# Start-up of the trunk: order of the first loads and of the high/low splits, and the first two xBC projection units on the tensor engine

A Trainium2 kernel in raw Bass, reviewed for correctness before it was run.

## The reference

~~~python
import math
import jax, jax.numpy as jnp
from jax import lax
import numpy as np
D_MODEL = 1024
BATCH = 1
SEQ = 512
DEPTH = 2
CHUNK = 64
Q_BLOCK = 128
EPS = 1e-6
ROPE_THETA = 10000.0
CONV_DIM = D_MODEL
CONV_W = 3
SSD_HEADS = 16
SSD_HEAD_DIM = 64
SSD_DIM = SSD_HEADS * SSD_HEAD_DIM
SSD_GROUPS = 2
SSD_STATE = 64
SSD_CONV_W = 4
SSD_CONV_DIM = SSD_DIM + 2 * SSD_GROUPS * SSD_STATE
IN_EVEN = 3 * CONV_DIM + SSD_DIM + SSD_CONV_DIM + SSD_HEADS
MIX_EVEN = CONV_DIM + SSD_DIM
DIFF_HEADS = 8
DIFF_HEAD_DIM = 64
D_FF = 2816
N_EXPERTS = 8
TOP_K = 2
MOE_BLOCK = 128
N_EVEN = (DEPTH + 1) // 2
N_ODD = DEPTH // 2
kernel_name = "hybrid_conv_ssd_diffattn_moe_trunk"
def rmsnorm(x, g):
    xf = x.astype(jnp.float32)
    xf = xf * lax.rsqrt(jnp.mean(xf * xf, axis=-1, keepdims=True) + EPS)
    return (xf * g.astype(jnp.float32)).astype(x.dtype)
def causal_dwconv(x, w):
    k, c = w.shape
    return lax.conv_general_dilated(
        x, w.astype(x.dtype)[:, None, :], window_strides=(1,), padding=[(k - 1, 0)],
        dimension_numbers=("NWC", "WIO", "NWC"), feature_group_count=c)
def swiglu(x, w_gate, w_up, w_down):
    return (jax.nn.silu(x @ w_gate) * (x @ w_up)) @ w_down
def ssd_scan(x, dt, a, bm, cm):
    b, s, g, r, p = x.shape
    n = bm.shape[-1]
    nc = s // CHUNK
    x = x.reshape(b, nc, CHUNK, g, r, p)
    dt = dt.reshape(b, nc, CHUNK, g, r)
    bm = bm.reshape(b, nc, CHUNK, g, n)
    cm = cm.reshape(b, nc, CHUNK, g, n)
    xdt = x * dt[..., None]
    a_cs = jnp.cumsum(jnp.moveaxis(dt * a, 2, -1), axis=-1)
    idx = jnp.arange(CHUNK)
    tri = idx[:, None] >= idx[None, :]
    seg = a_cs[..., :, None] - a_cs[..., None, :]
    decay = jnp.exp(jnp.where(tri, seg, -jnp.inf))
    cb = jnp.einsum("bclgn,bcsgn->bcgls", cm, bm)
    y_diag = jnp.einsum("bcgrls,bcsgrp->bclgrp", cb[:, :, :, None] * decay, xdt)
    decay_states = jnp.exp(a_cs[..., -1:] - a_cs)
    xw = xdt * jnp.moveaxis(decay_states, -1, 2)[..., None]
    states = jnp.einsum("bclgn,bclgrp->bcgrpn", bm, xw)
    chunk_decay = jnp.exp(a_cs[..., -1])
    def step(h, inp):
        st, dec = inp
        return h * dec[..., None, None] + st, h
    h0 = jnp.zeros((b, g, r, p, n), x.dtype)
    _, prev = lax.scan(step, h0, (jnp.moveaxis(states, 1, 0), jnp.moveaxis(chunk_decay, 1, 0)))
    prev = jnp.moveaxis(prev, 0, 1)
    y_off = jnp.einsum("bclgn,bcgrpn->bclgrp", cm, prev) * jnp.moveaxis(jnp.exp(a_cs), -1, 2)[..., None]
    return (y_diag + y_off).reshape(b, s, g, r, p)
def conv_ssd_mixer(h, w_in, conv_w, ssd_conv_w, ssd_conv_b, dt_bias, a_log, d_skip, ssd_norm_g, w_out):
    b, s, _ = h.shape
    proj = h @ w_in
    cuts = np.cumsum([CONV_DIM, CONV_DIM, CONV_DIM, SSD_DIM, SSD_CONV_DIM]).tolist()
    bg, cg, hv, z, xbc, dt_raw = jnp.split(proj, cuts, axis=-1)
    y_a = bg * causal_dwconv(cg * hv, conv_w)
    xbc = jax.nn.silu(causal_dwconv(xbc, ssd_conv_w) + ssd_conv_b.astype(xbc.dtype))
    xs, bm, cm = jnp.split(xbc, [SSD_DIM, SSD_DIM + SSD_GROUPS * SSD_STATE], axis=-1)
    r = SSD_HEADS // SSD_GROUPS
    f32 = jnp.float32
    dt = jax.nn.softplus(dt_raw.astype(f32) + dt_bias.astype(f32))
    a = -jnp.exp(a_log.astype(f32))
    xs5 = xs.astype(f32).reshape(b, s, SSD_GROUPS, r, SSD_HEAD_DIM)
    y = ssd_scan(xs5, dt.reshape(b, s, SSD_GROUPS, r), a.reshape(SSD_GROUPS, r),
                 bm.astype(f32).reshape(b, s, SSD_GROUPS, SSD_STATE),
                 cm.astype(f32).reshape(b, s, SSD_GROUPS, SSD_STATE))
    y = y + d_skip.astype(f32).reshape(SSD_GROUPS, r)[:, :, None] * xs5
    y = y.reshape(b, s, SSD_DIM) * jax.nn.silu(z.astype(f32))
    yg = y.reshape(b, s, SSD_GROUPS, SSD_DIM // SSD_GROUPS)
    yg = yg * lax.rsqrt(jnp.mean(yg * yg, axis=-1, keepdims=True) + EPS)
    y_b = (yg.reshape(b, s, SSD_DIM) * ssd_norm_g.astype(f32)).astype(h.dtype)
    return jnp.concatenate([y_a, y_b], axis=-1) @ w_out
def rope_tables(seq):
    inv = 1.0 / (ROPE_THETA ** (jnp.arange(0, DIFF_HEAD_DIM, 2, dtype=jnp.float32) / DIFF_HEAD_DIM))
    ang = jnp.arange(seq, dtype=jnp.float32)[:, None] * inv[None, :]
    return jnp.cos(ang), jnp.sin(ang)
def apply_rope(x, cos, sin):
    xf = x.astype(jnp.float32)
    half = xf.shape[-1] // 2
    x1, x2 = xf[..., :half], xf[..., half:]
    c, s_ = cos[None, :, None, :], sin[None, :, None, :]
    return jnp.concatenate([x1 * c - x2 * s_, x2 * c + x1 * s_], axis=-1).astype(x.dtype)
def diff_attention(h, w_qkv, q_norm, k_norm, lam_q1, lam_k1, lam_q2, lam_k2, sub_norm, w_o, lambda_init, cos, sin):
    b, s, _ = h.shape
    q, k, v = jnp.split(h @ w_qkv, 3, axis=-1)
    q = apply_rope(rmsnorm(q.reshape(b, s, 2 * DIFF_HEADS, DIFF_HEAD_DIM), q_norm), cos, sin)
    k = apply_rope(rmsnorm(k.reshape(b, s, 2 * DIFF_HEADS, DIFF_HEAD_DIM), k_norm), cos, sin)
    v = v.reshape(b, s, DIFF_HEADS, 2 * DIFF_HEAD_DIM)
    q = jnp.transpose(q, (0, 2, 1, 3))
    k = jnp.transpose(k, (0, 2, 1, 3))
    v = jnp.transpose(v, (0, 2, 1, 3))
    f32 = jnp.float32
    lam = (jnp.exp(jnp.sum(lam_q1.astype(f32) * lam_k1.astype(f32)))
           - jnp.exp(jnp.sum(lam_q2.astype(f32) * lam_k2.astype(f32))) + lambda_init)
    scale = 1.0 / math.sqrt(DIFF_HEAD_DIM)
    outs = []
    for q0 in range(0, s, Q_BLOCK):
        q1 = q0 + Q_BLOCK
        qb, kb, vb = q[:, :, q0:q1], k[:, :, :q1], v[:, :, :q1]
        sc = jnp.einsum("bhqd,bhkd->bhqk", qb, kb).astype(f32) * scale
        qpos = jnp.arange(q0, q1)
        kpos = jnp.arange(q1)
        mask = (kpos[None, :] // CHUNK) <= (qpos[:, None] // CHUNK)
        p = jax.nn.softmax(jnp.where(mask, sc, -jnp.inf), axis=-1)
        p = p.reshape(b, DIFF_HEADS, 2, Q_BLOCK, q1)
        a = p[:, :, 0] - lam * p[:, :, 1]
        outs.append(jnp.einsum("bhqk,bhkd->bhqd", a.astype(v.dtype), vb))
    o = jnp.concatenate(outs, axis=2)
    o = rmsnorm(o, sub_norm) * (1.0 - lambda_init)
    o = jnp.transpose(o, (0, 2, 1, 3)).reshape(b, s, DIFF_HEADS * 2 * DIFF_HEAD_DIM)
    return o @ w_o
def moe_swiglu(h, w_router, w_gate_e, w_up_e, w_down_e):
    b, s, d = h.shape
    t = b * s
    xf = h.reshape(t, d)
    logits = (xf @ w_router).astype(jnp.float32)
    top_logit, top_idx = lax.top_k(logits, TOP_K)
    gates = jax.nn.softmax(top_logit, axis=-1)
    flat_e = top_idx.reshape(-1)
    flat_tok = jnp.repeat(jnp.arange(t, dtype=jnp.int32), TOP_K)
    flat_g = gates.reshape(-1)
    order = jnp.argsort(flat_e)
    se, st, sg = flat_e[order], flat_tok[order], flat_g[order]
    counts = jnp.bincount(flat_e, length=N_EXPERTS)
    starts = jnp.cumsum(counts) - counts
    padded = (counts + MOE_BLOCK - 1) // MOE_BLOCK * MOE_BLOCK
    pends = jnp.cumsum(padded)
    pstarts = pends - padded
    n_assign = t * TOP_K
    dest = pstarts[se] + (jnp.arange(n_assign) - starts[se])
    cap = n_assign + N_EXPERTS * MOE_BLOCK
    n_blocks = cap // MOE_BLOCK
    slot_tok = jnp.full((cap,), t, jnp.int32).at[dest].set(st)
    slot_gate = jnp.zeros((cap,), jnp.float32).at[dest].set(sg)
    block_e = jnp.minimum(jnp.searchsorted(pends, jnp.arange(n_blocks) * MOE_BLOCK, side="right"), N_EXPERTS - 1)
    xpad = jnp.concatenate([xf, jnp.zeros((1, d), xf.dtype)], axis=0)
    xb = xpad[slot_tok].reshape(n_blocks, MOE_BLOCK, d)
    def expert_block(args):
        xblk, e = args
        return swiglu(xblk, w_gate_e[e], w_up_e[e], w_down_e[e])
    yb = lax.map(expert_block, (xb, block_e)).reshape(cap, d)
    out = jnp.zeros((t + 1, d), jnp.float32).at[slot_tok].add(yb.astype(jnp.float32) * slot_gate[:, None])
    return out[:t].astype(h.dtype).reshape(b, s, d)
def setup_inputs(seed: int = 0) -> dict:
    key = jax.random.key(seed)
    ks = iter(jax.random.split(key, 48))
    f32 = jnp.float32
    def normal(shape, scale):
        return jax.random.normal(next(ks), shape, f32) * scale
    def gain(shape):
        return 1.0 + normal(shape, 0.02)
    D, F, E = D_MODEL, D_FF, N_EXPERTS
    dt0 = jnp.exp(jax.random.uniform(next(ks), (N_EVEN, SSD_HEADS), f32) * (math.log(0.1) - math.log(0.001)) + math.log(0.001))
    inp = {
        "x": normal((BATCH, SEQ, D), 1.0),
        "even_norm_mix": gain((N_EVEN, D)),
        "even_w_in": normal((N_EVEN, D, IN_EVEN), D ** -0.5),
        "even_conv_w": normal((N_EVEN, CONV_W, CONV_DIM), CONV_W ** -0.5),
        "ssd_conv_w": normal((N_EVEN, SSD_CONV_W, SSD_CONV_DIM), SSD_CONV_W ** -0.5),
        "ssd_conv_b": normal((N_EVEN, SSD_CONV_DIM), 0.02),
        "ssd_dt_bias": dt0 + jnp.log(-jnp.expm1(-dt0)),
        "ssd_a_log": jnp.log(jax.random.uniform(next(ks), (N_EVEN, SSD_HEADS), f32, 1.0, 16.0)),
        "ssd_d": gain((N_EVEN, SSD_HEADS)),
        "ssd_norm_g": gain((N_EVEN, SSD_DIM)),
        "even_w_out": normal((N_EVEN, MIX_EVEN, D), MIX_EVEN ** -0.5),
        "even_norm_ffn": gain((N_EVEN, D)),
        "ffn_w_gate": normal((N_EVEN, D, F), D ** -0.5),
        "ffn_w_up": normal((N_EVEN, D, F), D ** -0.5),
        "ffn_w_down": normal((N_EVEN, F, D), F ** -0.5),
        "odd_norm_mix": gain((N_ODD, D)),
        "attn_w_qkv": normal((N_ODD, D, 3 * D), D ** -0.5),
        "attn_q_norm": gain((N_ODD, DIFF_HEAD_DIM)),
        "attn_k_norm": gain((N_ODD, DIFF_HEAD_DIM)),
        "attn_lambda_q1": normal((N_ODD, DIFF_HEAD_DIM), 0.1),
        "attn_lambda_k1": normal((N_ODD, DIFF_HEAD_DIM), 0.1),
        "attn_lambda_q2": normal((N_ODD, DIFF_HEAD_DIM), 0.1),
        "attn_lambda_k2": normal((N_ODD, DIFF_HEAD_DIM), 0.1),
        "attn_sub_norm": gain((N_ODD, 2 * DIFF_HEAD_DIM)),
        "attn_w_o": normal((N_ODD, D, D), D ** -0.5),
        "odd_norm_ffn": gain((N_ODD, D)),
        "moe_w_router": normal((N_ODD, D, E), D ** -0.5),
        "moe_w_gate": normal((N_ODD, E, D, F), D ** -0.5),
        "moe_w_up": normal((N_ODD, E, D, F), D ** -0.5),
        "moe_w_down": normal((N_ODD, E, F, D), F ** -0.5),
    }
    return inp
def reference(x, even_norm_mix, even_w_in, even_conv_w, ssd_conv_w, ssd_conv_b, ssd_dt_bias, ssd_a_log,
              ssd_d, ssd_norm_g, even_w_out, even_norm_ffn, ffn_w_gate, ffn_w_up, ffn_w_down,
              odd_norm_mix, attn_w_qkv, attn_q_norm, attn_k_norm, attn_lambda_q1, attn_lambda_k1,
              attn_lambda_q2, attn_lambda_k2, attn_sub_norm, attn_w_o, odd_norm_ffn,
              moe_w_router, moe_w_gate, moe_w_up, moe_w_down):
    cos, sin = rope_tables(x.shape[1])
    for layer in range(DEPTH):
        i = layer // 2
        if layer % 2 == 0:
            h = rmsnorm(x, even_norm_mix[i])
            x = x + conv_ssd_mixer(h, even_w_in[i], even_conv_w[i], ssd_conv_w[i], ssd_conv_b[i],
                                   ssd_dt_bias[i], ssd_a_log[i], ssd_d[i], ssd_norm_g[i], even_w_out[i])
            h = rmsnorm(x, even_norm_ffn[i])
            x = x + swiglu(h, ffn_w_gate[i], ffn_w_up[i], ffn_w_down[i])
        else:
            lambda_init = 0.8 - 0.6 * math.exp(-0.3 * layer)
            h = rmsnorm(x, odd_norm_mix[i])
            x = x + diff_attention(h, attn_w_qkv[i], attn_q_norm[i], attn_k_norm[i], attn_lambda_q1[i],
                                   attn_lambda_k1[i], attn_lambda_q2[i], attn_lambda_k2[i], attn_sub_norm[i],
                                   attn_w_o[i], lambda_init, cos, sin)
            h = rmsnorm(x, odd_norm_ffn[i])
            x = x + moe_swiglu(h, moe_w_router[i], moe_w_gate[i], moe_w_up[i], moe_w_down[i])
    return x
_drawn_inputs = setup_inputs
def setup_inputs(seed=0):
    import zlib
    import numpy as np
    out = dict(_drawn_inputs(seed))
    spreads = {}
    factors = {'ssd_norm_g': 2.799,
     'even_norm_ffn': 2.736,
     'attn_q_norm': 3.157,
     'attn_k_norm': 4.298,
     'attn_lambda_q1': 3.038,
     'attn_lambda_k1': 3.929,
     'attn_lambda_k2': 3.842,
     'attn_sub_norm': 21.672,
     'odd_norm_ffn': 8.0}
    for name, (base, spread) in spreads.items():
        noise = np.random.default_rng([zlib.crc32(name.encode()), seed]).standard_normal(out[name].shape)
        drawn = base * np.exp(spread * noise) if base else spread * noise
        out[name] = __import__('jax').numpy.asarray(drawn.astype(out[name].dtype))
    for name, factor in factors.items():
        out[name] = (out[name] * factor).astype(out[name].dtype)
    return out
~~~

## The kernel before

This version passed the check below.

Parts that the change does not touch are left out, as marked.

~~~python
import math
import numpy as np
import concourse.bass as bass
from concourse import mybir
F32 = mybir.dt.float32
F32R = mybir.dt.float32r
BF16 = mybir.dt.bfloat16
I32 = mybir.dt.int32
U32 = mybir.dt.uint32
ALU = mybir.AluOpType
ACT = mybir.ActivationFunctionType
AX = mybir.AxisListType
P = 128
D = 1024
SEQ = 512
NT = SEQ // P
KD = D // P
EPS = 1e-6
LINE = 1024
INFO = 8
ROW = D + INFO
NO_TOKEN = 1024.0
SSD_HEADS, SSD_HD, SSD_N = 16, 64, 64
GROUP_HEADS = SSD_HEADS // 2
XBC_TILES = (D + 4 * SSD_N) // P
COL_CG, COL_HV, COL_Z, COL_XBC = D, 2 * D, 3 * D, 4 * D
COL_END = 4 * D + XBC_TILES * P + SSD_HEADS
HEADS, HD = 16, 64
PAIRS = HEADS // 2
SCALE = 1.0 / math.sqrt(HD)
LAMBDA_INIT = 0.8 - 0.6 * math.exp(-0.3)
MASKED = 1e30
FF = 2816
FT = FF // P
HALF_FT = FT // 2
HALF_UNITS = (HALF_FT + 1) // 2
E = 8
GROUP = 32
CAP = 160
FREE = 132
SMALL = 4
WIDE = E - SMALL
RESTS = WIDE + 1
RANK_WIDTHS = (CAP,) + (FREE,) * WIDE + (P,) * (SMALL - 1)
EXTRA = 7
MAXPASS = E + EXTRA
ROUNDS = FT // 2
WSLOTS = 4
S_CHUNKS = 6
S_RAW = 8
S_HL = 6
S_AHEAD = 5
S_UNITS = 3 * (FT // 4 * 4 + FT % 4)
S_LOADS = S_UNITS // 2
RAW_SLOTS = 4
HL_SLOTS = 4
AHEAD = 3
UNIT = KD * P
U_XBC = 0
U_Z = U_XBC + XBC_TILES
U_A = U_Z + 8
U_OUT = U_A + 3 * KD
U_FF = U_OUT + 16
FF_HALF = 2 * HALF_FT + 2 * HALF_UNITS
U_QKV = U_FF + 2 * FF_HALF
U_WO = U_QKV + 24
N_UNITS = U_WO + 8
G_Z, G_OUT, G_DOWN, G_QKV, G_WO = 0, 2, (4, 5), 8, 15
HID_BANK = (4, 0)
TURN_BANK = (4, 4, 0, 4, 0)
FIRST_BANK = (0, 0, 4)
R_CONV, R_SCONV, R_SBIAS = 0, 3 * KD, 3 * KD + 4 * XBC_TILES
R_GAIN = R_SBIAS + XBC_TILES
R_FIRST = R_GAIN + KD
N_COLS = R_FIRST + KD
def build_trunk(nc, t, h_slots):
# ... lines 77 to 154 left out
    ps = nc.alloc_psum_tensor("ps", [P, 8, 512], F32)
    def tile_of(n, j):
        return NT - 1 - j if n == 4 else j
    def flat(ap):
        return ap.bitcast(F32)
    sems = {}
    def sem(name):
        sems[name] = nc.alloc_semaphore(name)
# ... lines 163 to 200 left out
    N = len(items)
    O_STEP = 23
    TURN_O, SCORE = 1, 4
# ... lines 204 to 216 left out
    w_qkv, w_o = t["attn_w_qkv"][0], t["attn_w_o"][0]
    units = [feature_unit(w_in, COL_XBC + P * f) for f in range(XBC_TILES)]
    units += [token_unit(w_in, 2 * k, COL_Z + 512 * g) for g in range(2) for k in range(4)]
    units += [feature_unit(w_in, c + P * a) for a in range(KD) for c in (COL_CG, COL_HV, 0)]
# ... lines 221 to 261 left out
        dve.wait_ge(moe_rms, tt + 1)
        r = moe_ss[:, 4 + tt:5 + tt]
        dve.reciprocal(r, r)
        dve.drain()
        dve.scalar_tensor_tensor(h_tok[:, tt, 0:D], x_sb[:, tt, :], r, gain[:], ALU.mult, ALU.mult).then_inc(h_made, 1)
    block = nc.Block()
    block.__enter__()
    @block.sync
    def _(sp):
        def load_x(tt):
            sp.dma_start(x_sb[:, tt, :], t["x"][0, tt * P:(tt + 1) * P, :]).then_inc(x_in[tt], 16)
        def load_features(j):
            sp.dma_start(x_feat[:, 2 * j:2 * j + 2, :],
                         t["x_features"][2 * j * P:2 * (j + 1) * P, :].rearrange("(k p) n -> p k n", p=P)).then_inc(feat_in[j], 16)
        def load_small():
            for i, name in enumerate(("ssd_dt_bias", "ssd_a_log", "ssd_d")):
                sp.dma_start(small[:, 16 * i:16 * i + 16], t[name][0].partition_broadcast(P)).then_inc(small_in, 16)
        def load(u):
            src, (k, n) = units[u]
            if u >= RAW_SLOTS:
                sp.wait_ge(lo_done, u - RAW_SLOTS + 1)
            sp.dma_start(raw[:, u % RAW_SLOTS, 0:k * n].rearrange("p (k n) -> p k n", k=k),
                         src).then_inc(unit_in[u % RAW_SLOTS], 16)
        def load_gain(k):
            sp.wait_ge(h_ready, NT * (k - 1))
            sp.dma_start(gain[:], gains[k][0].partition_broadcast(P)).then_inc(gain_in, 16)
        zero_blocks = range(0, h_slots.shape[0], P)
        for u in range(N_UNITS):
            load(u)
            if u == 0:
                sp.dma_start(cols[:, 0:N_COLS], t["columns"]).then_inc(cols_in, 16)
                for j in range(KD // 2):
                    load_features(j)
            if u == 1:
                load_x(0)
                load_x(1)
            if u == 2:
                load_x(2)
                load_x(3)
            if u == 3:
                load_small()
                sp.wait_ge(pads_ready, 2)
                sp.dma_start(w_dt[:, :, 0:SSD_HEADS],
                             w_in[:, COL_END - SSD_HEADS:COL_END].rearrange("(k p) n -> p k n", p=P)).then_inc(small_in, 16)
            if U_XBC + 5 <= u:
                if u == U_XBC + 5:
                    sp.wait_ge(masks_ready, 2)
                for r in zero_blocks[2 * (u - U_XBC - 5):2 * (u - U_XBC - 4)]:
                    m = min(P, h_slots.shape[0] - r)
                    sp.dma_start(h_slots[r:r + m, :], mix[0:m, :, :].rearrange("p a b -> p (a b)")[:, 0:ROW]
                                 ).then_inc(slots_zeroed, 16)
            if u == U_OUT + 3:
                sp.wait_ge(xs_turned, NT)
                sp.dma_start(y_gain[:], gains[1][0].partition_broadcast(P)).then_inc(gain_in, 16)
            if u == U_OUT + 8:
                load_gain(2)
            if u == U_FF + 8:
                load_gain(3)
            if u == U_FF + 2 * FF_HALF - 6:
                sp.wait_ge(ff_lo_done, FT)
                sp.dma_start(trig[:], t["rope"].rearrange("(t p) a c -> p t a c", p=P)).then_inc(att_in, 16)
                for i, name in enumerate(("attn_q_norm", "attn_k_norm", "attn_lambda_q1", "attn_lambda_k1",
                                          "attn_lambda_q2", "attn_lambda_k2")):
                    sp.dma_start(att_small[:, HD * i:HD * i + HD],
                                 t[name][0].partition_broadcast(P)).then_inc(att_in, 16)
# ... lines 327 to 330 left out
    def _(pe):
        def begin_unit(u):
            pe.wait_ge(lo_done, u + 1)
        def feature_out(u, bank, xh, xl):
            begin_unit(u)
            s = u % HL_SLOTS
            for k in range(KD):
                wh, wl = w_hi[:, s, k * P:(k + 1) * P], w_lo[:, s, k * P:(k + 1) * P]
                pe.matmul(ps[:, bank, :], wh, xh[:, k, :], start=(k == 0), stop=False)
                pe.matmul(ps[:, bank, :], wh, xl[:, k, :], start=False, stop=False)
                last = pe.matmul(ps[:, bank, :], wl, xh[:, k, :], start=False, stop=(k == KD - 1))
            last.then_inc(unit_used, 1)
        def token_out(g, u0, depth, source, between=None, tiles=range(NT)):
            b0 = 4 * (g % 2)
            for i in range((depth + 1) // 2):
                begin_unit(u0 + i)
                s = (u0 + i) % HL_SLOTS
                for tt in tiles:
                    if between:
                        between(i, tt)
                    for k in range(2 * i, min(2 * i + 2, depth)):
                        xh, xl = source(k, tt)
                        c = (k - 2 * i) * 512
                        wh, wl = w_hi[:, s, c:c + 512], w_lo[:, s, c:c + 512]
                        pe.matmul(ps[:, b0 + tt, :], xh, wh, start=(k == 0), stop=False)
                        pe.matmul(ps[:, b0 + tt, :], xh, wl, start=False, stop=False)
                        last = pe.matmul(ps[:, b0 + tt, :], xl, wh, start=False, stop=(k == depth - 1))
                last.then_inc(unit_used, 1)
        def token_out_last(g, u0, depth, source, between):
            b0, units_in = 4 * (g % 2), (depth + 1) // 2
            def add_unit(i, tt):
                s = (u0 + i) % HL_SLOTS
                for k in range(2 * i, min(2 * i + 2, depth)):
                    xh, xl = source(k, tt)
                    c = (k - 2 * i) * 512
                    wh, wl = w_hi[:, s, c:c + 512], w_lo[:, s, c:c + 512]
                    pe.matmul(ps[:, b0 + tt, :], xh, wh, start=(k == 0), stop=False)
                    pe.matmul(ps[:, b0 + tt, :], xh, wl, start=False, stop=False)
                    last = pe.matmul(ps[:, b0 + tt, :], xl, wh, start=False, stop=(k == depth - 1))
                return last
            for i in range(units_in - 4):
                begin_unit(u0 + i)
                for tt in range(NT):
                    last = add_unit(i, tt)
                last.then_inc(unit_used, 1)
            for i in range(units_in - 4, units_in):
                begin_unit(u0 + i)
                for tt in (0, 1):
                    last = add_unit(i, tt)
# ... lines 380 to 385 left out
            for i in range(units_in - 4, units_in):
                add_unit(i, 3).then_inc(unit_used, 1)
        def of(hi, lo, k0=0):
            return lambda k, tt: (hi[:, k - k0, tt * P:(tt + 1) * P], lo[:, k - k0, tt * P:(tt + 1) * P])
# ... lines 390 to 404 left out
        def first_features(n, u0, bank_free):
            for half in range(2):
                turned_parts(n, 2 * half + 1)
                cut = slice(256 * half, 256 * half + 256)
                for i in range(4):
# ... lines 410 to 419 left out
                    if half:
                        last.then_inc(unit_used, 1)
                    elif i < 2:
                        turn(n, 2 + i, normed_tile(n))
        def first_two_by_two(n, u0, bank_free):
# ... lines 425 to 445 left out
            for tt in (2, 3):
                turned_parts(n, tt)
                bank_free(tt)
                for i in range(4):
                    last = add_unit(i, tt)
                    if tt == 3:
                        last.then_inc(unit_used, 1)
                    elif i == 3:
                        last.then_inc(qkv_done, 1)
        def qkv_piece(g, i, tt, bank):
# ... lines 456 to 459 left out
            for k in (2 * i, 2 * i + 1):
                xh, xl = of(act_a_hi, act_a_lo)(k, tt)
                c = (k - 2 * i) * 512
                wh, wl = w_hi[:, s, c:c + 512], w_lo[:, s, c:c + 512]
                pe.matmul(ps[:, bank, :], xh, wh, start=(k == 0), stop=False)
                pe.matmul(ps[:, bank, :], xh, wl, start=False, stop=False)
                last = pe.matmul(ps[:, bank, :], xl, wh, start=False, stop=(k == KD - 1))
            if tt == NT - 1:
                last.then_inc(unit_used, 1)
            elif i == 3:
                last.then_inc(qkv_done, 1)
# ... lines 471 to 520 left out
                pe.wait_ge(lo_ev, i)
            if j == 0:
                pe.wait_ge(v_evac, 7 + half)
            for b in range(4):
                c = (4 * half + b) * P
                mm = pe.transpose(ps[:, turn_bank(j, half), b * P:(b + 1) * P], o_tok[:, j, c:c + P], ident[:])
            mm.then_inc(turned, 1)
        def out_piece(j, i, bank):
            u, tt = U_WO + i, j
            if j == 0:
                begin_unit(u)
            if i == 0 and 0 < j < NT - 1:
                pe.wait_ge(acc_evac, 40 + j)
            pe.wait_ge(lo_ev, 8 * 3 + 2 * j + i // 2 + 1)
            s = u % HL_SLOTS
            for k in (2 * i, 2 * i + 1):
                xh, xl = of(act_a_hi, act_a_lo)(k, tt)
                c = (k - 2 * i) * 512
                wh, wl = w_hi[:, s, c:c + 512], w_lo[:, s, c:c + 512]
                pe.matmul(ps[:, bank, :], xh, wh, start=(k == 0), stop=False)
                pe.matmul(ps[:, bank, :], xh, wl, start=False, stop=False)
                last = pe.matmul(ps[:, bank, :], xl, wh, start=False, stop=(k == KD - 1))
            if j == NT - 1:
                last.then_inc(unit_used, 1)
            elif i == 3:
                last.then_inc(tile_sum, 1)
        def keep_clock(n):
            for _ in range(n):
                pe.matmul(ps[:, 7, 0:P], ones[:], t_incl[:], start=True, stop=True)
        pe.wait_ge(masks_ready, 1)
        keep_clock(19)
        def xbc_unit(f, halfway=None):
            u = U_XBC + f
            begin_unit(u)
            s = u % HL_SLOTS
            if f >= 4:
                pe.wait_ge(xbc_conv, f - 3)
            for k in range(KD):
                if f == 0:
                    pe.wait_ge(feat_lo, k + 1)
                if halfway and k == KD // 2:
                    halfway()
                wh, wl = w_hi[:, s, k * P:(k + 1) * P], w_lo[:, s, k * P:(k + 1) * P]
                xh, xl = act_a_hi[:, k, :], act_a_lo[:, k, :]
                pe.matmul(ps[:, f % 4, :], wh, xh, start=(k == 0), stop=False)
                pe.matmul(ps[:, f % 4, :], wh, xl, start=False, stop=False)
                last = pe.matmul(ps[:, f % 4, :], wl, xh, start=False, stop=(k == KD - 1))
            last.then_inc(unit_used, 1)
        def spread_roots():
            pe.wait_ge(diag_made, 1)
            for tt in range(NT):
                mm = pe.matmul(ps[:, 6, tt * P:(tt + 1) * P], ones[:], root_diag[:, tt, :], start=True, stop=True)
            mm.then_inc(root_spread, 1)
        for f in range(XBC_TILES):
            xbc_unit(f, spread_roots if f == 2 else None)
        pe.wait_ge(diag_made, 2)
        for k in range(KD):
            g = slice(GROUP * (k % 4), GROUP * (k % 4) + GROUP)
            mm = pe.matmul(ps[g, 4, :], w_dt[:, k, :], x_feat[:, k, :], start=(k < 4), stop=(k >= 4), skip_group_check=True)
        mm.then_inc(dt_turned, 1)
        def turn_dt(i, tile):
            if i == 0:
                pe.wait_ge(xbc_conv, (XBC_TILES - 1, XBC_TILES, XBC_TILES - 3, XBC_TILES - 2)[tile])
            if (i, tile) == (1, 0):
                pe.wait_ge(dt_evac, 1)
                for tt in range(NT):
                    mm = pe.matmul(ps[:, 5, tt * SSD_HEADS:(tt + 1) * SSD_HEADS], dt_rows[:, tt * P:(tt + 1) * P], dt_back[:],
                                   start=True, stop=True)
                mm.then_inc(dt_turned, 1)
        token_out(G_Z, U_Z, KD, of(act_a_hi, act_a_lo), turn_dt, (2, 3, 0, 1))
        pe.wait_ge(dt_made, 1)
        def running_sums(i, tile):
            if (i, tile) == (3, 2):
                pe.wait_ge(z_evac, NT)
                pe.wait_ge(dt_made, 2)
                for c in range(NT):
                    d = logs_again[:, c * P:(c + 1) * P]
                    mm = pe.matmul(ps[:, 3, c * P:(c + 1) * P], d, t_incl[:], start=True, stop=True)
                for kind, summed in enumerate((t_incl, t_gt, ones)):
                    mm = pe.matmul(ps[:, 2, kind * 64:kind * 64 + 64], summed[:], dts[:, 1, :], start=True, stop=True)
                mm.then_inc(sums_done, 1)
        token_out(G_Z + 1, U_Z + 4, KD, of(act_a_hi, act_a_lo), running_sums)
        def ssd_first(c):
            ts = slice(c * P, (c + 1) * P)
# ... lines 605 to 607 left out
            else:
                pe.wait_ge(xbc_silu, XBC_TILES)
                pe.wait_ge(z_evac, 2 * NT)
                pe.wait_ge(dt_made, 3)
# ... lines 612 to 643 left out
        for a in range(KD):
            if a == 0:
                pe.wait_ge(z_evac, NT)
            else:
                pe.wait_ge(cg_evac, a)
            feature_out(U_A + 3 * a, 0, act_a_hi, act_a_lo)
            if a % 2:
                decay_sums(a // 2, 2)
            if a >= 1:
                pe.wait_ge(cghv_ready, a)
            feature_out(U_A + 3 * a + 1, 1, act_a_hi, act_a_lo)
            if a % 2:
                decay_sums(a // 2, 3)
            if a >= 1:
                pe.wait_ge(bg_used, a)
            else:
                pe.wait_ge(es_ready, 1)
            feature_out(U_A + 3 * a + 2, 2, act_a_hi, act_a_lo)
            (ssd_second if a % 2 else ssd_first)(a // 2)
        def turn_y(i, tile):
# ... lines 664 to 814 left out
        for i in range(4):
            add_unit(i, 3).then_inc(unit_used, 1)
            if i == 0:
                turn_x(2)
# ... lines 819 to 828 left out
    def _(act):
        made = [0]
        def high_parts(upto):
            while made[0] <= min(upto, N_UNITS - 1):
                u = made[0]
                act.wait_ge(unit_in[u % RAW_SLOTS], 16 * (u // RAW_SLOTS + 1))
                if u >= HL_SLOTS:
                    act.wait_ge(unit_used, u - HL_SLOTS + 1)
                act.activation(w_hi[:, u % HL_SLOTS, 0:size(u)], raw[:, u % RAW_SLOTS, 0:size(u)],
                               ACT.Copy).then_inc(hi_done, 1)
                made[0] += 1
        def after(u):
            high_parts(u + AHEAD)
            act.wait_ge(unit_used, u + 1)
        def root_mean_square(k, tt, dump):
            act.drain()
# ... lines 845 to 848 left out
        def turned_high(n, hi, u0, scale=1.0, last_two=None):
            for tt in range(NT):
                if tt == 1:
                    high_parts(u0 + AHEAD)
                if last_two and tt == 2:
                    last_two()
# ... lines 855 to 862 left out
        def norm_by_tile(k, n, u0, tile_ready):
            def roots(tt):
                tile_ready(tt)
                root_mean_square(k, tt, ff_gate[:].rearrange("p a b -> p (a b)"))
            def high(tt):
                for half in range(2):
                    i = 8 * (n - 1) + 2 * tt + half
                    act.wait_ge(turned, i + 1)
                    act.activation(act_a_hi[:, 4 * half:4 * half + 4, tt * P:(tt + 1) * P],
                                   ps[:, TURN_BANK[n] + i % 4, :].rearrange("p (a b) -> p a b", a=4),
                                   ACT.Copy).then_inc(hi_ev, 1)
            roots(0)
            roots(1)
            high(0)
            high(1)
            roots(2)
            high_parts(u0 + 2)
            roots(3)
            high_parts(u0 + 3)
            high(2)
            high(3)
        act.wait_ge(pads_ready, 1)
        load_root_table()
        act.wait_ge(cols_in, 16)
        high_parts(0)
        for k in range(KD):
            if k % 2 == 0:
                act.wait_ge(feat_in[k // 2], 16)
            act.activation(act_a_hi[:, k, :], x_feat[:, k, :], ACT.Copy, scale=cols[:, R_FIRST + k:R_FIRST + k + 1]
                           ).then_inc(feat_hi, 1)
        high_parts(1)
        for tt in range(NT):
            act.wait_ge(x_in[tt], 16)
            root_mean_square(0, tt, htmp[:])
            if tt == 1:
                high_parts(2)
        high_parts(3)
        def silu_xbc(f):
            act.wait_ge(xbc_conv, f + 1)
            act.activation(xbcT[:, f, :], xbc_acc[:, f % 2, :], ACT.Silu).then_inc(xbc_silu, 1)
        for f in range(XBC_TILES):
            high_parts(U_XBC + f + AHEAD + 1)
            silu_xbc(f)
        for g in range(2):
            high_parts(U_Z + 4 * g + AHEAD)
            if g == 0:
                high_parts(U_Z + 4)
            after(U_Z + 4 * g + 3)
            for tt in range(NT):
                act.activation(zs[:, tt, 512 * g:512 * g + 512], ps[:, 4 * g + tt, :], ACT.Silu,
                               scale=stat[:, 4 + tt:5 + tt]).then_inc(z_evac, 1)
            if g == 0:
                act.wait_ge(dt_made, 1)
                act.activation(dts[:, 3, :], dts[:, 2, :], ACT.Exp, scale=-1.0)
                act.activation(small[:, 48:64], small[:, 16:32], ACT.Exp).then_inc(dt_exp, 1)
        def ssd_first(c):
            act.wait_ge(xs_turned, c + 1)
            if c >= 1:
                act.wait_ge(ssd_out, c)
                act.wait_ge(dx_ready, c)
            act.activation(xs[:, 0:512], ps[:, 4, :], ACT.Copy)
            act.activation(xs[:, 512:1024], ps[:, 5, :], ACT.Copy)
            act.activation(b_tok[:], ps[:, 3, 0:P], ACT.Copy).then_inc(xs_evac, 1)
            if c == 0:
                act.wait_ge(slots_zeroed, 16 * ((h_slots.shape[0] + P - 1) // P))
# ... lines 928 to 941 left out
        for a in range(KD):
            high_parts(U_A + 3 * a + AHEAD)
            if a % 2:
                decays(a // 2, 2)
            high_parts(U_A + 3 * a + 2 + AHEAD)
            if a % 2:
                decays(a // 2, 3)
            act.wait_ge(unit_used, U_A + 3 * a + 3)
            act.wait_ge(bg_used, a + 1)
            act.activation(act_b_hi[:, a, :], conv_acc, ACT.Copy).then_inc(ya_hi, 1)
            if a == KD - 1:
                high_parts(U_OUT + 1 + AHEAD)
            (ssd_second if a % 2 else ssd_first)(a // 2)
        act.drain()
        act.activation(stat[:, 48:56], stat[:, 40:48], ACT.Sqrt, scale=2.0 / D,
                       bias=stat[:, 60:61]).then_inc(y_rms, 1)
        turned_high(1, act_a_hi, U_OUT)
        high_parts(U_FF - 1)
        load_root_table()
        norm_by_tile(1, 2, U_FF, lambda tt: act.wait_ge(acc_evac, 5 + tt))
        for half in range(2):
            u0 = U_FF + half * FF_HALF
            for f in range(HALF_FT):
# ... lines 965 to 968 left out
                act.activation(ff_gate[:, n % 2, :], ps[:, HID_BANK[half] + 2 * (n % 2), :], ACT.Silu).then_inc(ff_silu, 1)
                high_parts(u0 + 2 * f + 1 + AHEAD)
                act.wait_ge(ff_mul, n + 1)
                if half and f == 0:
                    act.wait_ge(unit_used, u0)
                act.activation(ff_hi[:, f, :], ff_val[:, n % 2, :], ACT.Copy).then_inc(ff_hi_done, 1)
            high_parts(min(u0 + FF_HALF - 1 + AHEAD, U_QKV - 1))
        load_root_table()
        norm_by_tile(2, 3, U_QKV, lambda tt: act.wait_ge(acc_evac, 21 + tt))
        act.wait_ge(lam_exp, 1)
        act.activation(head_ss[:, 34:36], head_ss[:, 32:34], ACT.Exp).then_inc(lam_exp, 1)
        def tile_summed(g, tt):
            if tt < NT - 1:
                act.wait_ge(qkv_done, 3 * g + tt + 1)
            else:
                act.wait_ge(unit_used, U_QKV + 4 * g + 4)
        def keep_qk(n, bank):
            act.wait_ge(qk_turned, n + 1)
# ... lines 987 to 1093 left out
    def _(pool):
        made = [0]
        def low_parts(upto):
            while made[0] <= min(upto, N_UNITS - 1):
                u = made[0]
                if u == 1:
                    pool.wait_ge(lo_done, 2)
                    made[0] += 1
                    continue
                pool.wait_ge(hi_done, u + 1)
                step = 256 if u >= U_QKV + 20 else 1024
                for c in range(0, size(u), step):
                    cut = slice(c, min(c + step, size(u)))
                    ins = pool.tensor_tensor(w_lo[:, u % HL_SLOTS, cut], raw[:, u % RAW_SLOTS, cut],
                                             flat(w_hi[:, u % HL_SLOTS, cut]), ALU.subtract)
                ins.then_inc(lo_done, 1)
                made[0] += 1
        pool.memset(ones[:], 1.0)
# ... lines 1112 to 1151 left out
        for a in range(KD):
# ... lines 1153 to 1157 left out
            pool.tensor_tensor(act_b_lo[:, a, :], conv_acc, flat(act_b_hi[:, a, :]),
                               ALU.subtract).then_inc(ya_lo, 1)
            if a % 2 and a < KD - 1:
                log_decays(a // 2 + 1, 0)
# ... lines 1162 to 1169 left out
        for half in range(2):
            u0 = U_FF + half * FF_HALF
            for f in range(HALF_FT):
                n = half * HALF_FT + f
                low_parts(u0 + 2 * f + 1 + AHEAD)
                pool.wait_ge(ff_hi_done, n + 1)
                pool.tensor_tensor(ff_lo[:, f, :], ff_val[:, n % 2, :], flat(ff_hi[:, f, :]),
                                   ALU.subtract).then_inc(ff_lo_done, 1)
            low_parts(u0 + FF_HALF - 1 + AHEAD)
        low_parts(U_WO - 1)
# ... lines 1180 to 1197 left out
    def _(dve):
        def turned_low(n, tt, hi, lo, scale=1.0):
            cut = slice(tile_of(n, tt) * P, (tile_of(n, tt) + 1) * P)
            for half in range(2):
                dve.wait_ge(hi_ev, 8 * (n - 1) + 2 * tt + half + 1)
                dve.scalar_tensor_tensor(lo[:, 4 * half:4 * half + 4, cut],
                                         ps[:, TURN_BANK[n] + (2 * tt + half) % 4, :].rearrange(
                                             "p (a b) -> p a b", a=4), scale, flat(hi[:, 4 * half:4 * half + 4, cut]),
                                         ALU.mult, ALU.subtract).then_inc(lo_ev, 1)
        def add_tile(g, tt, c0):
            xx = x_sb[:, tt, c0:c0 + 512]
# ... lines 1209 to 1218 left out
        def add_and_norm(k, g, last_unit):
# ... lines 1220 to 1223 left out
                add_tile(g, tt, 512)
            norm_tile(k, n, 0)
            norm_tile(k, n, 1)
            dve.wait_ge(tile_sum, 3 * k)
            add_tile(g, 2, 512)
            turned_low(n, 0, act_a_hi, act_a_lo)
            turned_low(n, 1, act_a_hi, act_a_lo)
            norm_tile(k, n, 2)
            dve.wait_ge(unit_used, last_unit + 1)
            add_tile(g, 3, 512)
            norm_tile(k, n, 3)
            turned_low(n, 2, act_a_hi, act_a_lo)
            turned_low(n, 3, act_a_hi, act_a_lo)
        def col(r):
            return cols[:, r:r + 1]
        def add_to_x(g, last_unit, c0):
            dve.wait_ge(unit_used, last_unit + 1)
            for tt in range(NT):
                xx = x_sb[:, tt, c0:c0 + 512]
                dve.tensor_tensor(xx, ps[:, 4 * (g % 2) + tt, :], xx, ALU.add).then_inc(acc_evac, 1)
        dve.memset(stat[:, 60:61], EPS)
        dve.memset(conv_in[:], 0.0)
        dve.drain().then_inc(pads_ready, 1)
        dve.memset(w_dt, 0.0)
        dve.drain().then_inc(pads_ready, 1)
        dve.wait_ge(cols_in, 16)
        for k in range(KD):
            dve.wait_ge(feat_hi, k + 1)
            dve.scalar_tensor_tensor(act_a_lo[:, k, :], x_feat[:, k, :], col(R_FIRST + k), flat(act_a_hi[:, k, :]),
                                     ALU.mult, ALU.subtract).then_inc(feat_lo, 1)
        dve.wait_ge(hi_done, 2)
        dve.tensor_tensor(w_lo[:, 1, :], raw[:, 1, :], flat(w_hi[:, 1, :]), ALU.subtract)
        dve.wait_ge(lo_done, 1)
        dve.drain().then_inc(lo_done, 1)
        dve.wait_ge(masks_ready, 1)
        for tt in range(NT):
            dve.wait_ge(rms_done, tt + 1)
            r = stat[:, 4 + tt:5 + tt]
            dve.reciprocal(r, r)
            dve.drain()
            ins = dve.tensor_scalar(root_diag[:, tt, :], ident[:], r, None, ALU.mult)
        ins.then_inc(diag_made, 1)
        dve.reduce_sum(dt_back[:], ident[:].rearrange("p (q r) -> p r q", q=4)[:, 0:SSD_HEADS, :], AX.X)
        dve.wait_ge(root_spread, 1)
        dve.tensor_copy(root_sb, ps[:, 6, :])
        dve.drain()
        dve.tensor_tensor(root_sq, root_sb, root_sb, ALU.mult)
        for f in range(XBC_TILES):
            w = [col(R_SCONV + XBC_TILES * j + f) for j in range(4)]
            src, acc = ps[:, f % 4, :], xbc_acc[:, f % 2, :]
            dve.wait_ge(unit_used, U_XBC + f + 1)
            dve.tensor_tensor(src, src, root_sb, ALU.mult)
            if f >= 2:
                dve.wait_ge(xbc_silu, f - 1)
            dve.drain()
            dve.tensor_scalar(acc, src, w[3], col(R_SBIAS + f), ALU.mult, ALU.add)
            for j in range(1, 4):
                dve.drain()
                ins = dve.scalar_tensor_tensor(acc[:, j:SEQ], src[:, 0:SEQ - j], w[3 - j], acc[:, j:SEQ], ALU.mult, ALU.add)
            ins.then_inc(xbc_conv, 1)
            if f == 4:
                dve.wait_ge(small_in, 64)
                dve.tensor_tensor(w_dt[:, :, 0:SSD_HEADS], w_dt[:, :, 0:SSD_HEADS],
                                  cols[:, R_FIRST:R_FIRST + KD].unsqueeze(2).to_broadcast([P, KD, SSD_HEADS]), ALU.mult)
# ... lines 1288 to 1325 left out
        def c_apart_for(c):
# ... lines 1327 to 1330 left out
            dve.drain().then_inc(c_apart, 1)
        dve.wait_ge(xbc_silu, XBC_TILES)
        number, below, upto, four_p, chosen, rest, first, past = (state[:, 0:P], state[:, P:2 * P], state[:, 2 * P:3 * P],
                                                                  *(state[:, 384 + i:385 + i] for i in range(5)))
        half = slice(64, P)
        dve.wait_ge(masks_ready, 2)
        dve.reduce_sum(own_head, ident[:].rearrange("p (q r) -> p r q", q=4)[:, 0:SSD_HEADS, :], AX.X)
        dve.tensor_scalar(first[64:96, :], four_p[64:96, :], -320.0, None, ALU.add)
        dve.tensor_scalar(first[96:P, :], four_p[96:P, :], -384.0, None, ALU.add)
        dve.drain()
        dve.reduce_sum(chosen, own_head, AX.X)
# ... lines 1342 to 1412 left out
        for a in range(KD):
            w = [col(R_CONV + KD * j + a) for j in range(3)]
            if a % 2:
                weigh(a // 2, 2)
            dve.wait_ge(unit_used, U_A + 3 * a + 1)
            dve.tensor_tensor(cg_sb, ps[:, 0, :], root_sq, ALU.mult).then_inc(cg_evac, 1)
            dve.wait_ge(unit_used, U_A + 3 * a + 2)
            dve.drain()
            v = ps[:, 1, :]
# ... lines 1422 to 1432 left out
            ins.then_inc(cghv_ready, 1)
            dve.wait_ge(unit_used, U_A + 3 * a + 3)
            g = ps[:, 2, :]
            dve.tensor_tensor(g, g, root_sb, ALU.mult)
# ... lines 1437 to 1454 left out
        for half in range(2):
            u0 = U_FF + half * FF_HALF
            for f in range(HALF_FT):
                n = half * HALF_FT + f
                dve.wait_ge(unit_used, u0 + 2 * f + 2)
                dve.wait_ge(ff_silu, n + 1)
                if n >= 2:
# ... lines 1462 to 1556 left out
        def add_out(j, bank):
            if j < NT - 1:
                dve.wait_ge(tile_sum, 7 + j)
            else:
                dve.wait_ge(unit_used, U_WO + 4)
            xx = x_sb[:, j, 0:512]
            dve.tensor_tensor(xx, ps[:, bank, :], xx, ALU.add).then_inc(acc_evac, 1)
# ... lines 1564 to 1613 left out
        dve.wait_ge(gain_in, 64)
        dve.wait_ge(lo_done, N_UNITS)
        moe_norm(0)
        moe_norm(1)
# ... lines 1618 to 1624 left out
        dve.tensor_scalar(rt[:, 632:640], iota_e, -1.0, float(E - 1), ALU.mult, ALU.add)
        dve.wait_ge(unit_used, N_UNITS)
        add_tile(G_WO + 1, 3, 512)
        best_two(1)
# ... lines 1629 to 1644 left out
def build_experts(nc, out, h_slots, acc_evac, soft_end, x_sb, sem, place, ps, gain, gain_in, ident, ones, t_incl, stat,
# ... lines 1646 to 1709 left out
    ORDER_MADE, EXTRAS_MADE, SLOTS_MADE = 1, 2, 3
# ... lines 1711 to 1844 left out
    def _(pe):
        def keep_clock(n, bank):
            for _ in range(n):
                pe.matmul(ps[:, bank, :], ident[:], x_sb[:, 0, 0:512], start=True, stop=True)
# ... lines 1849 to 1878 left out
        def turn_y(lo, n, bank=6):
            for k in range(KD):
                mm = pe.transpose(ps[0:n, bank + k // 4, (k % 4) * P:(k % 4 + 1) * P], yT[:, k, lo:lo + n], ident[:])
            mm.then_inc(y_turned, 1)
        def hidden_tile(f, bank, s, width, first=False):
            c = (f % 2) * P
            for i in range(2):
# ... lines 1886 to 1942 left out
        def small_pass(t):
            xh, xl = s_x_hi[t % 2], s_x_lo[t % 2]
            def products(out, sh, sl, u, cut, first, last):
                wh, wl = s_hi[u % S_HL][:, cut], s_lo[u % S_HL][:, cut]
                pe.matmul(out, sh, wh, start=first, stop=False, skip_group_check=True)
# ... lines 1948 to 2081 left out
    def _(act):
# ... lines 2083 to 2112 left out
        made = [0]
        def high_parts(upto):
            while made[0] <= min(upto, SMALL * S_UNITS - 1):
                u = made[0]
# ... lines 2117 to 2281 left out
    def _(dve):
# ... lines 2283 to 2441 left out
        def small_x_low(t):
            for h in range(2):
                dve.wait_ge(s_x_high, 2 * t + h + 1)
                dve.tensor_tensor(s_x_lo[t % 2][:, 4 * h:4 * h + 4, :], ps[:, 6 + h, :].rearrange("p (a b) -> p a b", a=4),
                                  s_x_hi[t % 2][:, 4 * h:4 * h + 4, :].bitcast(F32), ALU.subtract).then_inc(s_x_low, 1)
        made = [0]
        def low_parts(upto):
# ... lines 2449 to 2452 left out
        def small_pass(t):
            def hidden_low(r):
# ... lines 2455 to 2457 left out
                dve.tensor_tensor(s_hid_lo[:, r % 2, 0:n], ps[:, turned_bank(t, r), 0:n], s_hid_hi[:, r % 2, 0:n].bitcast(F32),
                                  ALU.subtract).then_inc(s_hid_low, 1)
            for r in range(S_CHUNKS):
                g = t * S_CHUNKS + r
# ... lines 2462 to 2549 left out
INPUTS = ["x", "even_norm_mix", "even_w_in", "even_conv_w", "ssd_conv_w", "ssd_conv_b", "ssd_dt_bias", "ssd_a_log",
# ... lines 2551 to 2554 left out
def build(nc, t, out):
    h_slots = nc.dram_tensor("h_slots", (MAXPASS * CAP, ROW), F32, kind="Internal").ap()
# ... lines 2557 to 2565 left out
def kernel(**inputs):
# ... lines 2567 to 2570 left out
    for name in INPUTS:
        a = np.ascontiguousarray(inputs[name])
        arrays[f"in_{name}"] = a
        t[name] = nc.dram_tensor(f"in_{name}", a.shape, mybir.dt.from_np(a.dtype), kind="ExternalInput").ap()
# ... lines 2575 to 2577 left out
    for name in ("x_features", "columns"):
        t[name] = nc.dram_tensor(f"in_{name}", arrays[f"in_{name}"].shape, F32, kind="ExternalInput").ap()
    t["rope"] = nc.dram_tensor("in_rope", (SEQ, 2, HD // 2), F32, kind="ExternalInput").ap()
    out = nc.dram_tensor("out_x", (1, SEQ, D), F32, kind="ExternalOutput").ap()
# ... lines 2582 to 2584 left out
~~~

## The change

The change aims to shorten the start of the kernel by letting the tensor engine begin real work as soon as the first features and the high half of the first weight unit exist. The loads interleave features with the first two weight units. ScalarE and VectorE split unit 1 after four of the eight feature blocks, and a new routine interleaves the products of units 0 and 1 in two PSUM banks. Fewer warm-up matmuls are issued, because the real products start earlier.

~~~diff
--- before.py
+++ after.py
@@ -288,12 +288,14 @@
         zero_blocks = range(0, h_slots.shape[0], P)
         for u in range(N_UNITS):
             load(u)
             if u == 0:
+                load_features(0)
                 sp.dma_start(cols[:, 0:N_COLS], t["columns"]).then_inc(cols_in, 16)
-                for j in range(KD // 2):
-                    load_features(j)
+                load_features(1)
             if u == 1:
+                load_features(2)
+                load_features(3)
                 load_x(0)
                 load_x(1)
             if u == 2:
                 load_x(2)
@@ -547,18 +549,52 @@
         def keep_clock(n):
             for _ in range(n):
                 pe.matmul(ps[:, 7, 0:P], ones[:], t_incl[:], start=True, stop=True)
         pe.wait_ge(masks_ready, 1)
-        keep_clock(19)
+        keep_clock(11)
+        def first_two_units():
+            def out(u):
+                return ps[:, u % 4, :]
+            def by_high(u, k):
+                s = u % HL_SLOTS
+                wh = w_hi[:, s, k * P:(k + 1) * P]
+                if u == U_XBC:
+                    pe.wait_ge(feat_hi, k + 1)
+                pe.matmul(out(u), wh, act_a_hi[:, k, :], start=(k == 0), stop=False)
+                if u == U_XBC:
+                    pe.wait_ge(feat_lo, k + 1)
+                pe.matmul(out(u), wh, act_a_lo[:, k, :], start=False, stop=False)
+            def by_low(u, k):
+                wl = w_lo[:, u % HL_SLOTS, k * P:(k + 1) * P]
+                return pe.matmul(out(u), wl, act_a_hi[:, k, :], start=False, stop=(k == KD - 1))
+            first, second = U_XBC, U_XBC + 1
+            pe.wait_ge(hi_done, first + 1)
+            by_high(first, 0)
+            by_high(first, 1)
+            begin_unit(first)
+            by_low(first, 0)
+            by_low(first, 1)
+            for k in (2, 3):
+                by_high(first, k)
+                by_low(first, k)
+            pe.wait_ge(hi_done, second + 1)
+            for k in range(4):
+                by_high(second, k)
+            begin_unit(second)
+            for k in range(4):
+                by_low(second, k)
+            for u in (first, second):
+                for k in range(4, KD):
+                    by_high(u, k)
+                    last = by_low(u, k)
+                last.then_inc(unit_used, 1)
         def xbc_unit(f, halfway=None):
             u = U_XBC + f
             begin_unit(u)
             s = u % HL_SLOTS
             if f >= 4:
                 pe.wait_ge(xbc_conv, f - 3)
             for k in range(KD):
-                if f == 0:
-                    pe.wait_ge(feat_lo, k + 1)
                 if halfway and k == KD // 2:
                     halfway()
                 wh, wl = w_hi[:, s, k * P:(k + 1) * P], w_lo[:, s, k * P:(k + 1) * P]
                 xh, xl = act_a_hi[:, k, :], act_a_lo[:, k, :]
@@ -570,9 +606,10 @@
             pe.wait_ge(diag_made, 1)
             for tt in range(NT):
                 mm = pe.matmul(ps[:, 6, tt * P:(tt + 1) * P], ones[:], root_diag[:, tt, :], start=True, stop=True)
             mm.then_inc(root_spread, 1)
-        for f in range(XBC_TILES):
+        first_two_units()
+        for f in range(2, XBC_TILES):
             xbc_unit(f, spread_roots if f == 2 else None)
         pe.wait_ge(diag_made, 2)
         for k in range(KD):
             g = slice(GROUP * (k % 4), GROUP * (k % 4) + GROUP)
@@ -889,13 +926,14 @@
             if k % 2 == 0:
                 act.wait_ge(feat_in[k // 2], 16)
             act.activation(act_a_hi[:, k, :], x_feat[:, k, :], ACT.Copy, scale=cols[:, R_FIRST + k:R_FIRST + k + 1]
                            ).then_inc(feat_hi, 1)
-        high_parts(1)
+            if k == 3:
+                high_parts(1)
         for tt in range(NT):
             act.wait_ge(x_in[tt], 16)
             root_mean_square(0, tt, htmp[:])
-            if tt == 1:
+            if tt == 0:
                 high_parts(2)
         high_parts(3)
         def silu_xbc(f):
             act.wait_ge(xbc_conv, f + 1)
@@ -1250,12 +1288,13 @@
         for k in range(KD):
             dve.wait_ge(feat_hi, k + 1)
             dve.scalar_tensor_tensor(act_a_lo[:, k, :], x_feat[:, k, :], col(R_FIRST + k), flat(act_a_hi[:, k, :]),
                                      ALU.mult, ALU.subtract).then_inc(feat_lo, 1)
-        dve.wait_ge(hi_done, 2)
-        dve.tensor_tensor(w_lo[:, 1, :], raw[:, 1, :], flat(w_hi[:, 1, :]), ALU.subtract)
-        dve.wait_ge(lo_done, 1)
-        dve.drain().then_inc(lo_done, 1)
+            if k == 3:
+                dve.wait_ge(hi_done, 2)
+                dve.tensor_tensor(w_lo[:, 1, :], raw[:, 1, :], flat(w_hi[:, 1, :]), ALU.subtract)
+                dve.wait_ge(lo_done, 1)
+                dve.drain().then_inc(lo_done, 1)
         dve.wait_ge(masks_ready, 1)
         for tt in range(NT):
             dve.wait_ge(rms_done, tt + 1)
             r = stat[:, 4 + tt:5 + tt]
~~~

## The check

The check is the build for the chip, then a run in the instruction-level simulator with its race detector on. The run must end, and the outputs must be finite and agree with the reference within bounds. The ways it can end:

A. it passes
B. a data race: two accesses to the same memory (SBUF, PSUM or DRAM) that nothing orders, a PSUM bank conflict among them
C. a semaphore race: a wait that different increments can meet, or an increment or clear that is not ordered with a wait and can change what the wait sees
D. deadlock or hang: instructions wait on each other for ever, whether the build finds the cycle, the simulator stops, or the run times out
E. NaN or inf turns up in an output or on the way
F. wrong values: finite, but they differ from the reference by more than the check allows
G. a read of memory that was never written or still holds another tile's data, or an access out of bounds
H. the build refuses the kernel: no space, an operand or instruction that the hardware rules do not allow, or a check of the builder such as low-precision accumulation
I. the chip stops the program with an error

## The review, before the run

**Operands of the new products.** `first_two_units` no longer begins with `begin_unit`, so each operand needs its own wait.
- `w_hi` slot 0 is covered by `pe.wait_ge(hi_done, first + 1)`, and only ScalarE increments `hi_done`.
- `act_a_hi[:, k]` is covered by `feat_hi >= k + 1`, and `act_a_lo[:, k]` by `feat_lo >= k + 1`.
- `w_lo` slot 0 is first read by `by_low(first, 0)`, after `begin_unit(first)` (`lo_done >= 1`).
- Unit 1 skips the feature waits. Its first four products follow unit 0's k = 0..3, and its k = 4..7 follow unit 0's k = 4..7 in the last loop. PE has therefore already seen `feat_hi` and `feat_lo` at 4 and then 8.
- `w_hi` and `w_lo` slot 1 are covered by `hi_done >= 2` and `lo_done >= 2`.

**Shared counter `lo_done`.** Pool makes count 1. VectorE makes count 2 only after `dve.wait_ge(lo_done, 1)`, through `dve.drain().then_inc(lo_done, 1)`. Pool waits for 2 before unit 2. The wait for 1 therefore cannot be met by VectorE's increment, and the drain still follows the write of `w_lo[:, 1, :]`.

**What the moved increments used to imply.** `lo_done >= 2` once meant that all eight `act_a_lo` blocks were written; now it means four.
- PE is the reader of `act_a_lo` in this phase, and it waits for `feat_lo` up to 8 before unit 2.
- SP uses `lo_done` only for `raw` slots. `load(5)` reuses slot 1 after both ScalarE and VectorE have read it.
- `hi_done >= 2` now implies four feature blocks, but VectorE still waits for `feat_hi` on each k. Pool's next wait, `hi_done >= 3`, still follows all eight.

**Deadlock.**
- ScalarE runs unit 0 high, k = 0..3, unit 1 high, k = 4..7. After `pads_ready` 1, it waits only on `cols_in`, `feat_in` and `unit_in`.
- SP issues all of those loads before its first blocking wait (`pads_ready`, 2 at u = 3).
- VectorE, after k = 3, needs `hi_done` 2 and `lo_done` 1. Pool needs `hi_done` 1 for the latter.
- PE needs `feat_lo` 2 before unit 0's low half, then 4, then `lo_done` 2, then 8. VectorE supplies these in that order.
- A cycle would need Pool to wait for late features before unit 0's low part. Pool's opening is partly hidden, but nothing shown has such a wait.
- `high_parts(2)` after tt = 0 waits only for `unit_in[2]`. That load does not depend on the root-mean-square work.

**PSUM.** Units 0 and 1 use banks 0 and 1, and each group covers its whole bank. The Trainium skill's PSUM page limits a `first_mm` clear to the written bank and quadrants, so two open groups in different banks are independent. `token_out` already interleaves four banks. Each group starts once, at its k = 0 high-high product, and stops once, at `by_low(u, 7)`. VectorE touches bank 0 only after `unit_used >= 1`. Bank 0 is written again at f = 4 after `xbc_conv >= 1`. Warm-up stays in bank 7.

**Slot reuse and counts.**
- `last.then_inc(unit_used, 1)` fires once per unit, in order, after the unit's last read. ScalarE's write of unit 4 waits for 1 and of unit 5 for 2.
- `range(2, XBC_TILES)` continues with unit 2, so `unit_used` still reaches 12 in this phase.
- `spread_roots` still hangs on f = 2, and `feat_hi` and `feat_lo` still end at 8.

**Loads.** Features, columns, units and x tiles have separate semaphores or slots, so reordering the issue is harmless. `cols_in` is waited for by both ScalarE and VectorE before `col(R_FIRST + k)` is used.

**Numerics.** There are 24 products per output as before: hi·hi, hi·lo and lo·hi over eight k. Only the summation order changes, which is rounding-level. A flipped expert choice in the MoE is conceivable but unlikely.

The place that deserves the least trust is VectorE's wait on `lo_done` in the middle of its feature loop, because Pool's opening is not fully visible.

Chances: A 92%, B 2%, C 1%, D 2%, E 0.5%, F 1.5%, G 0.5%, H 0.5%, I 0%.

Forecast: A.

## The result

The version passed the check. It also gave the right result on a Trainium2 chip.

## Which parts matter

Each of these was run through the same check:

- the change without its part at lines 559 to 560 (from `if f == 0:`) of the kernel before: passed the check
- the change without its part at lines 897 to 1257 (from `if tt == 1:`) of the kernel before: passed the check

## Why

The change lets PE start products before unit 0's low half exists, so every operand once covered by `begin_unit` or the old `feat_lo` wait in `xbc_unit` needs its own cover.

**High operands.** `pe.wait_ge(hi_done, first + 1)` covers `w_hi` slot 0. `pe.wait_ge(feat_hi, k + 1)` and `pe.wait_ge(feat_lo, k + 1)` stand before the products that read those blocks. If `begin_unit(first)` had been moved down without the `hi_done` wait, PE's read of `w_hi` slot 0 would have rested on `feat_hi` 1 alone, which ScalarE raises on an instruction issued after that slot's write. Not run.

**Unit 1 has no feature waits.** In `by_high` they apply only for `u == U_XBC`. Program order on PE covers the rest. Unit 0 takes k = 0, 1, then 2, 3, before `by_high(second, k)` for k = 0..3. In the last loop, `for u in (first, second)` puts unit 0's k = 4..7 first, so PE has passed `feat_hi` and `feat_lo` 8 before unit 1 reads blocks 4 to 7. With that pair reversed, unit 1 would have read block 4 after waits for only four blocks. Not run.

**One counter, two producers.** Pool brings `lo_done` to 1. VectorE passes `dve.wait_ge(lo_done, 1)` before `dve.drain().then_inc(lo_done, 1)`, and Pool passes `pool.wait_ge(lo_done, 2)` before unit 2. So the values 1, 2 and 3 each have one possible producer. Without the wait for 1, VectorE's increment could have met `begin_unit(first)` while `w_lo` slot 0 was unfinished. Not run.

**Weaker meaning of count 2.** `lo_done >= 2` now implies four written `act_a_lo` blocks, where it used to imply eight. PE does not rely on that meaning, and did not before: unit 0's own waits go up to `feat_lo` 8, and units 2 onward follow on the same engine. `load(5)` uses count 2 only for `raw` slot 1. VectorE's read of that slot is done by then, and so is ScalarE's, because VectorE waited for `hi_done` 2.

**No cycle through PE.** ScalarE's first wait on PE in the printed code is for unit 4: `act.wait_ge(unit_used, u - HL_SLOTS + 1)`, a wait for 1. It comes after all eight features and units 0 to 3. VectorE's feature loop waits on ScalarE and, after k = 3, on Pool's count 1. The run that left out the part from `if tt == 1:` through VectorE's old unit-1 lines passed. With those lines after all eight blocks again, PE's new order still completes, so it works with VectorE's split of unit 1 at either of the two places.

**Two open groups.** `out(u)` is `ps[:, u % 4, :]`, so units 0 and 1 accumulate in banks 0 and 1. The Trainium skill's PSUM page says that a starting matmul clears the written-bits of its whole bank on the quadrants it writes, and then overwrites its output. Each output here fills its bank, so had both units shared one bank, unit 1's k = 0 product would have overwritten unit 0's sum, and unit 0's products from k = 4 on would have been added to unit 1's. Not run. In this phase VectorE touches bank 0 only after `dve.wait_ge(unit_used, U_XBC + f + 1)`, when PE has gone on to another bank, and PE takes bank 0 again for unit 4 after `xbc_conv` 1.

**Counts.** Each of the two units increments `unit_used` once, after its k = 7 product. `XBC_TILES` is (1024 + 4 * 64) / 128 = 10, so `range(2, XBC_TILES)` supplies the other eight and the total is still ten. The order of summation changes, but the 24 products per output do not, and the result stayed within bounds.

**What is not settled.** The run that kept `if f == 0:` in `xbc_unit` proves little: the loop now starts at 2, so that branch never runs. No run removed one of the new waits, so whether each is needed rests on reading. Pool's opening is partly left out, and the passing run shows that it causes no cycle. No timing is shown, so the speed aim is open.

## On a chip

A simulator pass alone is not a run on the chip; the Trainium skill's PSUM page says that two engines in one bank and quadrant at once raise an error on the chip, not a stall. Here the version also gave the right result on a Trainium2 chip, which supports the ordering but is not shown over many runs or at other clock states.

## The review in hindsight

The forecast was right. The deciding step was the operand-by-operand check of `first_two_units`, above all "Unit 1 skips the feature waits", which was closed by counting the order of unit 0's blocks before unit 1's.

The second sound step was asking what `lo_done >= 2` used to imply and finding the printed readers that might still depend on it. The deadlock section ordered the engines from the printed waits.

The place named as least trusted, VectorE's wait on `lo_done` inside the feature loop, proved harmless: the kernel passes with that block inside the loop and with it after the loop. The reservation about Pool's opening was fair, since those lines are left out. One number in the review is wrong: it says that `unit_used` reaches 12 in this phase, but `XBC_TILES` is 10, so it reaches 10. The conclusion that the count is unchanged still holds.

## What to carry to other kernels

When a change starts a consumer earlier by splitting one wait into several, list each operand and name the wait, or the earlier wait on the same engine, that covers it. When a producer's increment moves, ask what the old count implied beyond its name and look for readers that leaned on it. When two accumulation groups are open at once, check that neither starts in a bank and quadrant where the other is open; here they lie in different banks and each starts exactly once.
